# A change to a kernel

A Trainium2 kernel in raw Bass. Each change is traced through the code before it is run; then its result is given, and at the end why.

## The inputs

From the reference program:

~~~python
D_MODEL = 1024
BATCH = 1
SEQ = 128
DEPTH = 1
DEC_BATCH = 1
DEC_SEQ = 512
PAST_LEN = 256
GRID_W = 64
D_CONV = 512
CONV_K = 31
D_MLSTM = 512
N_HEADS = 4
HEAD_DIM = D_MLSTM // N_HEADS
CHUNK = 64
N_GROUPS = 4
EXPERTS_PER_GROUP = 4
N_EXPERTS = N_GROUPS * EXPERTS_PER_GROUP
TOP_K_IN_GROUP = 2
D_EXPERT = 256
N_ADA = 6
EPS = 1e-6
N_IN = 2 * D_CONV + 4 * D_MLSTM + 4 * N_HEADS + 2 * D_MODEL
kernel_name = 'hybrid_conv_mlstm_hmoe_diffusion_step'
_drawn_inputs = setup_inputs
def setup_inputs(seed: int = 0) -> dict:
    key = jax.random.key(seed)
    ks = jax.random.split(key, 32)
    nrm = lambda k, shape, s: jax.random.normal(k, shape, jnp.float32) * s
    D = D_MODEL
    f_bias = jnp.linspace(3.0, 6.0, N_HEADS, dtype=jnp.float32)
    gate_sel = jnp.array([0.0, 1.0], jnp.float32)[None, None, :, None]
    b_gates = nrm(ks[12], (DEPTH, 2, 2, N_HEADS), 0.1) + gate_sel * f_bias
    return {
        'x_prompt': nrm(ks[0], (BATCH, SEQ, D), 1.0),
        'x_sample': nrm(ks[1], (DEC_BATCH, DEC_SEQ, D), 1.0),
        'state_C': nrm(ks[2], (DEC_BATCH, DEPTH, 2, N_HEADS, HEAD_DIM, HEAD_DIM), 0.3),
        'state_n': nrm(ks[3], (DEC_BATCH, DEPTH, 2, N_HEADS, HEAD_DIM), 0.3),
        'state_m': nrm(ks[4], (DEC_BATCH, DEPTH, 2, N_HEADS), 0.5),
        'c': nrm(ks[5], (DEC_BATCH, D), 1.0),
        'c_ctx': nrm(ks[6], (D,), 1.0),
        'norm1_g': 1.0 + nrm(ks[7], (DEPTH, D), 0.05),
        'w_ada': nrm(ks[8], (DEPTH, D, N_ADA * D), 0.5 * D ** -0.5),
        'b_ada': nrm(ks[9], (DEPTH, N_ADA * D), 0.02),
        'w_in': nrm(ks[10], (DEPTH, D, N_IN), D ** -0.5),
        'b_in': nrm(ks[11], (DEPTH, N_IN), 0.02),
        'b_gates': b_gates,
        'w_dw': nrm(ks[13], (DEPTH, CONV_K, D_CONV), CONV_K ** -0.5),
        'b_dw': nrm(ks[14], (DEPTH, D_CONV), 0.02),
        'conv_ln_g': 1.0 + nrm(ks[15], (DEPTH, D_CONV), 0.05),
        'conv_ln_b': nrm(ks[16], (DEPTH, D_CONV), 0.02),
        'w_conv_out': nrm(ks[17], (DEPTH, D_CONV, D), D_CONV ** -0.5),
        'mlstm_hn_g': 1.0 + nrm(ks[18], (DEPTH, D_MLSTM), 0.05),
        'w_mlstm_out': nrm(ks[19], (DEPTH, D_MLSTM, D), D_MLSTM ** -0.5),
        'w_o': nrm(ks[20], (DEPTH, D, D), D ** -0.5),
        'norm2_g': 1.0 + nrm(ks[21], (DEPTH, D), 0.05),
        'w_rg': nrm(ks[22], (DEPTH, D, N_GROUPS), D ** -0.5),
        'b_rg': nrm(ks[23], (DEPTH, N_GROUPS), 0.01),
        'w_re': nrm(ks[24], (DEPTH, D, N_EXPERTS), D ** -0.5),
        'b_re': nrm(ks[25], (DEPTH, N_EXPERTS), 0.01),
        'w_e_gate': nrm(ks[26], (DEPTH, N_EXPERTS, D, D_EXPERT), D ** -0.5),
        'w_e_up': nrm(ks[27], (DEPTH, N_EXPERTS, D, D_EXPERT), D ** -0.5),
        'w_e_down': nrm(ks[28], (DEPTH, N_EXPERTS, D_EXPERT, D), D_EXPERT ** -0.5),
        'norm_final_g': 1.0 + nrm(ks[29], (D,), 0.05),
    }
def setup_inputs(seed=0):
    import zlib
    import numpy as np
    out = dict(_drawn_inputs(seed))
    spreads = {}
    factors = {'state_C': 8.0,
     'state_n': 8.0,
     'state_m': 8.0,
     'b_dw': 8.0,
     'conv_ln_g': 6.649,
     'conv_ln_b': 7.014,
     'mlstm_hn_g': 8.0,
     'norm2_g': 2.88,
     'b_rg': 8.0,
     'b_re': 7.197}
    for name, (base, spread) in spreads.items():
        noise = np.random.default_rng([zlib.crc32(name.encode()), seed]).standard_normal(out[name].shape)
        drawn = base * np.exp(spread * noise) if base else spread * noise
        out[name] = __import__('jax').numpy.asarray(drawn.astype(out[name].dtype))
    for name, factor in factors.items():
        out[name] = (out[name] * factor).astype(out[name].dtype)
    return out
~~~

## The kernel

This version passes the check below. Parts that the changes do not touch are left out, as marked.

~~~python
from contextlib import ExitStack
import concourse.bass as bass
from concourse import mybir
P = 128
D = 1024
KT = D // P
TP, TL = 128, 512
T = TP + TL
NT = T // P
HALF = T // 2
H, HD = 4, 128
DI = H * HD
# ... lines 13 to 22 left out
NE, GE, NG = 16, 4, 4
DE = 256
CAP = P
OVER = 9
NB = NE + OVER
NS = NB + NB % 2
FILL = (NS - NE) // 2
CH = 2048
RING = 4
# ... lines 32 to 38 left out
AX = mybir.AxisListType.X
MUL, ADD, SUB, MAX, MIN = ALU.mult, ALU.add, ALU.subtract, ALU.max, ALU.min
# ... lines 41 to 47 left out
    def z(kind, n, with_ada=True):
# ... lines 49 to 58 left out
    for kind, n in (("v", 2), ("k", 2), ("q", 2), ("gma", 4), ("o", 2)):
# ... lines 60 to 74 left out
    for kind, i in UNITS:
# ... lines 76 to 78 left out
        elif kind in ZKINDS:
# ... lines 80 to 91 left out
def build(nc, a, out):
    top = ExitStack()
    block_stack = ExitStack()
    def sem(name):
        return top.enter_context(nc.semaphore(name))
    def keep(name, shape, dt=F32):
# ... lines 98 to 103 stand in the diff
    ones = keep("ones", [P, P])
    onesb = keep("onesb", [P, P], BF16)
    mask = keep("mask", [P, 2, P], BF16)
# ... lines 107 to 115 left out
    rms = keep("rms", [P, 32])
    bqs = keep("bqs", [P, CT])
    lgs = keep("lgs", [P, CT])
    K = 1024
    spans = []
    def place(name, at, shape, dt=F32):
        with ExitStack() as s:
            if at:
                s.enter_context(nc.sbuf_tensor(f"gap_{name}", [P, int(at)], mybir.dt.uint8))
            t = s.enter_context(nc.sbuf_tensor(name, shape, dt))
        return t
    w_h = place("w_h", 138 * K, [P, RING, CH], F32R)
    w_l = place("w_l", 170 * K, [P, RING, CH], F32R)
    w_raw = place("w_raw", 170 * K, [P, RING, CH])
# ... lines 130 to 175 left out
    sgb = place("sgb", 40 * K, [P, KT, T])
    hmt = place("hmt", VT0, [P, H, T])
    ml = place("ml", 40 * K, [P, KT, T], F32R)
# ... lines 179 to 187 stand in the diff
    R0 = CV0 + 8 * K
    lg = place("lg", R0, [P, NT, 20])
    wr = place("wr", R0 + 512, [P, KT, 20])
    rb = place("rb", R0 + 1536, [P, 20])
    iota = place("iota", R0 + 2 * K, [P, P])
    upper = place("upper", R0 + 2560, [P, P], BF16)
    wgt = place("wgt", R0 + 3 * K, [P, NT, 2])
    row_i = place("row_i", R0 + 3 * K + 64, [P, NT, 2], I32)
# ... lines 196 to 211 stand in the diff
    down_raw = [place("down_raw0", 130 * K, [P, 1, CH]), place("down_raw1", 36 * K, [P, 1, CH])]
    xh = place("xh", 68 * K, [P, 2, KT, P], F32R)
    xl = place("xl", 76 * K, [P, 2, KT, P], F32R)
    xg = place("xg", 84 * K, [P, 2, D])
    yy = place("yy", 92 * K, [P, 2, D])
# ... lines 217 to 222 left out
    bg2 = place("bg2", R0 + 5 * K, [P, 2, D])
# ... lines 224 to 228 left out
    hsqr = place("hsqr", 76 * K, [P, D])
    plane = lambda n, w: r1[:, n, 0:NT * w].rearrange("p (t w) -> p t w", w=w)
    rexp = [plane(0, NG), plane(1, 1)]
    psum = top.enter_context(nc.psum_tensor("psum", [P, 8, 512], F32))
    flat = psum[:, :, :].rearrange("p b n -> p (b n)")
    x_in, vec_in, gw_in, late_in = sem("x_in"), sem("vec_in"), sem("gw_in"), sem("late_in")
# ... lines 235 to 251 left out
    mod_st = sem("mod_st")
# ... lines 253 to 268 left out
        sem(n) for n in ("hn_inv", "hn_rstd", "hn_scaled", "hn_pe", "hmt_done"))
    o_done = sem("o_done")
    conv_step, ln_pe, ln_cent, ln_sq, ln_inv, ln_rstd, ln_norm, ln_y = (
        sem(n) for n in ("conv_step", "ln_pe", "ln_cent", "ln_sq", "ln_inv", "ln_rstd", "ln_norm", "ln_y"))
    sga_done = sem("sga_done")
# ... lines 274 to 282 stand in the diff
        sem(n) for n in ("h2_ss", "h2_inv", "h2_rstd", "h2_dve", "h2_pe", "h2_ev", "lg_done", "lg_free"))
    h2_st = sem("h2_st")
    rt_x, rt_exp, rt_pe = sem("rt_x"), sem("rt_exp"), sem("rt_pe")
    picked, hots, tables = sem("picked"), sem("hots"), sem("tables")
    e_hi, e_lo, d_hi, d_lo, e_used = (sem(n) for n in ("e_hi", "e_lo", "d_hi", "d_lo", "e_used"))
# ... lines 288 to 291 left out
        sem(n) for n in ("gu_done", "sil_done", "act_done", "at_done", "a_hi", "a_lo", "dn_done"))
# ... lines 293 to 296 left out
        sem(n) for n in ("f_scaled", "f_both", "f_gated", "f_sum", "f_ss", "f_inv", "f_rstd", "f_out"))
# ... lines 298 to 305 left out
        if kind in WCOL:
            c = WCOL[kind] + i * 256
            return a["w_in"][0, :, c:c + 256].rearrange("(k p) n -> p k n", p=P)
        if kind in ("wc", "wm"):
# ... lines 310 to 320 left out
    def raw_landed(eng, g):
        eng.wait_ge(raw_in[g % RING], 16 * (g // RING + 1))
    VEC_IN = 16 * (len(VROWS) + 1)
    GATE_IN = 16 * 8 + 32
    def chunk_used(eng, g):
        kind, i = UNITS[g]
        if TILES_OF[g]:
            eng.wait_ge(z_done, TILES_OF[g][-1][0] + 1)
        elif kind in ("wc", "wm"):
            eng.wait_ge(ab_done, 8 * (i + 1))
        else:
            eng.wait_ge(wo_done, NT * (i + 1))
    def split_matmuls(pe, dst, pairs):
        n = 3 * len(pairs)
        k = 0
        for lh, ll, rh, rl in pairs:
            for left, right in ((lh, rh), (lh, rl), (ll, rh)):
# ... lines 338 to 359 stand in the diff
        col = lambda n: r1[:, n, 0:NT]
        over = lambda ap, w: ap.unsqueeze(2).to_broadcast([P, NT, w])
        desc = r1[:, 19, 0:NG]
        then(dve.tensor_scalar(desc, iota[:, 0:NG], -1.0, float(NG), MUL, ADD))
        def first_max(src, top, hot, t1, t2):
            then(dve.tensor_reduce(top, src, AX, MAX))
# ... lines 366 to 371 left out
        dve.tensor_tensor(rexp[0], gl, over(col(2), NG), SUB).then_inc(rt_x, 1)
        then(dve.tensor_tensor(four(6), el, plane(3, NG).unsqueeze(3).to_broadcast([P, NT, NG, GE]), MUL))
        then(dve.tensor_reduce(plane(7, GE), four(6).rearrange("p t g e -> p t e g"), AX, ADD))
        first_max(plane(7, GE), col(8), plane(9, GE), plane(4, GE), col(5))
        then(dve.scalar_tensor_tensor(out=plane(10, GE), in0=plane(9, GE), scalar=NEG, in1=plane(7, GE), op0=MUL, op1=ADD))
        first_max(plane(10, GE), col(11), plane(12, GE), plane(4, GE), col(5))
        dve.tensor_tensor(r1[:, 1, 0:NT], col(11), col(8), SUB).then_inc(rt_x, 1)
        for n, hot in ((13, 9), (14, 12)):
# ... lines 380 to 427 stand in the diff
        then(dve.tensor_reduce(over_e, orow[:, :, :], AX, ADD))
        then(dve.tensor_scalar(over_e, over_e, float(NE - 1), None, MIN))
        dve.tensor_copy(expert_i[:, 0:NE], iota[:, 0:NE])
        dve.tensor_copy(expert_i[:, NE:NS], over_e)
        odds, pairs = r1[:, 18, 0:(NS - NE) // 2], r1[:, 18, 8:9]
        then(dve.tensor_scalar(odds, iota[:, 0:NS - NE:2], incl[:, NE - 1:NE], None, ALU.is_lt))
# ... lines 434 to 437 left out
        then(dve.scalar_tensor_tensor(out=r1[:, 17, 0:NS], in0=r1[:, 16, NS:2 * NS], scalar=float(P), in1=r1[:, 16, 0:NS],
                                      op0=MUL, op1=ADD))
        dve.tensor_copy(slot_i[:, :], r1[:, 17, 0:NS]).then_inc(tables, 1)
    def pair_count(eng):
        eng.wait_ge(tables, 1)
        return eng.value_load(pairs_i[0:1, 0:1], min_val=0, max_val=(NS - NE) // 2) + NE // 2
    def over_pairs(eng, pairs, body):
        body(0, True, False)
        with eng.Fori(1, pairs - 1) as j:
# ... lines 447 to 452 stand in the diff
            pool.tensor_tensor(tick[:, n:n + 1], ap, ap, ADD)
        def gather(j, s, count):
            pool.tensor_copy(slot_b[:, s:s + 1], slot_i[:, bass.ds(count, 1)]).then_inc(slot_set, 1)
# ... lines 456 to 460 left out
        def body(j, first, last):
            for s in range(2):
# ... lines 463 to 468 left out
                pool.tensor_tensor(down_l[s][:, 0, :], down_raw[s][:, 0, :], down_h[:, s, :].bitcast(F32),
                                   SUB).then_inc(d_lo, 1)
# ... lines 471 to 476 left out
        for t in range(NT):
            for i, buf in enumerate((ya, yb)):
                pool.indirect_dma_start(out=buf[:, t, :], out_offset=None, in_=y_d,
                                        in_offset=bass.IndirectOffsetOnAxis(ap=row_i[:, t, i:i + 1], axis=0),
                                        bounds_check=NS * CAP - 1).then_inc(yg_in[t], 16)
# ... lines 482 to 487 left out
        for g, (kind, i) in enumerate(UNITS):
# ... lines 489 to 562 left out
    def _(pe):
        def turn(dst, src, n=P):
            return pe.transpose(dst, src, ident[0:n, 0:n])
# ... lines 566 to 693 left out
        for g, (kind, i) in enumerate(UNITS):
# ... lines 695 to 746 left out
        for half in range(2):
            g = UNIT_AT["wc", half]
            pe.wait_ge(lo_done, g - NRAW_ADA + 2)
            for m in range(4):
                for br in range(2):
# ... lines 752 to 758 left out
                    for k in range(4):
                        if half == 0 and m == 0:
                            pe.wait_ge(b_lo, 4 * br + k + 1)
                        cols = slice(k * 512 + m * P, k * 512 + (m + 1) * P)
                        hi, lo = w_h[:, slot, cols], w_l[:, slot, cols]
                        for x, (w, r) in enumerate(((hi, hh), (hi, hl), (lo, hh))):
                            for q in range(2):
# ... lines 766 to 782 stand in the diff
            for t in range(NT):
                n = NT * i + t
                if n >= 4:
                    pe.wait_ge(wo_free, n - 3)
                elif n < 2:
                    pe.wait_ge(ab_free, 16)
                for k in range(KT):
                    if i == 0 and t == 0:
                        pe.wait_ge(m_lo, k + 1)
                    l_hi, l_lo = mh[:, k, t * P:(t + 1) * P], ml[:, k, t * P:(t + 1) * P]
                    w_hi, w_lo = (w[:, g % RING, k * 256:(k + 1) * 256] for w in (w_h, w_l))
                    for x, (l, r) in enumerate(((l_hi, w_hi), (l_hi, w_lo), (l_lo, w_hi))):
# ... lines 795 to 819 stand in the diff
                pe.matmul(psum[:, 5, t * NE:(t + 1) * NE], onesb[:, :], picks[:, s, :], start=(s == 0), stop=False)
            pe.matmul(psum[:, 5, t * NE:(t + 1) * NE], upper[:, :], picks[:, t, :], start=(t == 0), stop=True)
        for t in range(NT):
            mm = pe.matmul(psum[:, 5, NT * NE:(NT + 1) * NE], onesb[:, :], picks[:, t, :], start=(t == 0),
                           stop=(t == NT - 1))
        mm.then_inc(rt_pe, 1)
        pe.wait_ge(hots, 1)
# ... lines 827 to 845 left out
        def down(s, b, first=False):
# ... lines 847 to 851 left out
                pe.wait_ge(y_dve, b)
            for q in range(2):
                cols = lambda w, j: w[:, j * D + q * 512:j * D + (q + 1) * 512]
# ... lines 855 to 862 stand in the diff
            for s in range(2):
                b = 2 * j + s
                start = first and s == 0
# ... lines 866 to 870 left out
                pe.wait_ge(e_lo, 2 * b + 2)
                pe.wait_ge(x_lo, 2 * b + 2)
                both = lambda w, k: w[:, :, k * DE:(k + 1) * DE]
                split_matmuls(pe, psum[:, s, :], [(xh[:, s, k, :], xl[:, s, k, :], both(wh, k), both(wl, k))
                                                  for k in range(KT)]).then_inc(gu_done, 1)
# ... lines 876 to 881 left out
    def _(act):
        def raw_hi(g):
            raw_landed(act, g)
            act.activation(w_h[:, g % RING, :], w_raw[:, g % RING, :], ACT.Copy).then_inc(hi_done, 1)
# ... lines 886 to 929 left out
        def turned(kind, h):
# ... lines 931 to 933 left out
            dst = vtok[:, h, :, 0:HD] if kind == "v" else ktok[:, h, :, :]
# ... lines 935 to 947 left out
        def state_share(ci, i):
            h, d = CHAINS[ci]
            n, c, col = NT * ci + i, chunk_order(d)[i], 4 * d + h
# ... lines 951 to 958 left out
        def chain(ci):
            h, d = CHAINS[ci]
            order = chunk_order(d)
            col = 4 * d + h
# ... lines 963 to 987 left out
        def evacuate(tile, kind, i):
# ... lines 989 to 994 left out
            bias = lambda base: vcol[:, base + i:base + i + 1]
# ... lines 996 to 1013 left out
            elif kind == "gate":
# ... lines 1015 to 1017 left out
                act.activation(halves(gz[0:64, 1, :]), pair(tile, slice(64, P)), ACT.Identity,
                               bias=gsum[:, 1:2]).then_inc(z_free, 1)
# ... lines 1020 to 1053 left out
            elif kind == "gmb":
                act.wait_ge(o_done, H)
                z(sgb[:, i, :], ACT.Sigmoid, V_BMB)
                if i == 0:
                    act.wait_ge(ln_cent, CT)
                    for c in range(CT):
                        if c >= 2:
                            act.wait_ge(ln_pe, c)
                        act.activation(lsq[:, c % 2, :], conv[:, accp(c), 0:YW], ACT.Square).then_inc(ln_sq, 1)
                if i == 3:
                    act.wait_ge(ln_inv, 1)
                    act.activation(lnr[:, :], lnr[:, :], ACT.Sqrt).then_inc(ln_rstd, 1)
                    for c in range(CT):
                        act.wait_ge(ln_norm, c + 1)
                        act.activation(conv[:, accp(c), 0:YW], conv[:, accp(c), 0:YW], ACT.Silu,
                                       bias=vcol[:, V_LB + c:V_LB + c + 1], scale=vcol[:, V_LG + c:V_LG + c + 1]).then_inc(ln_y, 1)
        for g, (kind, i) in enumerate(UNITS):
# ... lines 1071 to 1074 left out
            for t in INPUT_AT.get(g, ()):
                input_turned(t)
            if NRAW_ADA // 2 <= g < NRAW_ADA:
                for k in range(2 * g - NRAW_ADA, 2 * g - NRAW_ADA + 2):
# ... lines 1079 to 1084 stand in the diff
                for c in range(CT):
                    act.activation(hh[:, c, 0:TP], conv[:, accp(c), 0:TP], ACT.Copy)
                    act.activation(hh[:, c, TP:T].rearrange("p (r w) -> p r w", w=GW), lat(accp(c), U1 - U0), ACT.Copy).then_inc(b_hi, 1)
                for h in range(H):
# ... lines 1089 to 1120 stand in the diff
                act.activation(down_h[:, s, :], down_raw[s][:, 0, :], ACT.Copy).then_inc(d_hi, 1)
            else:
# ... lines 1123 to 1137 stand in the diff
            act.activation(src, src, ACT.Exp).then_inc(rt_exp, 1)
        def x_high(s, b, q, first=False):
            act.wait_ge(xt_done, 2 * b + q + 1)
            if not first:
                act.wait_ge(gu_done, b - 1)
            act.activation(xh[:, s, 4 * q:4 * q + 4, :], psum[:, 2 + q, :].rearrange("p (k n) -> p k n", k=4),
                           ACT.Copy).then_inc(x_hi, 1)
        def a_high(b, first=False):
# ... lines 1146 to 1148 left out
            act.activation(ah[:, :, :], psum[:, 4, 0:DE].rearrange("p (j n) -> p j n", j=2), ACT.Copy).then_inc(a_hi, 1)
        def y_left(s, j, b, first=False):
# ... lines 1151 to 1153 left out
            act.activation(yy[:, s, 0:512], psum[:, 5, :], ACT.Copy).then_inc(y_act, 1)
        def store_y(s, b):
            act.wait_ge(y_act, b + 1)
            act.wait_ge(y_dve, b + 1)
            act.dma_start(y_d[bass.ds(b * CAP, CAP), :], yy[:, s, :]).then_inc(y_st[s], 16)
# ... lines 1159 to 1200 left out
        for t in range(NT):
            act.wait_ge(f_out, t + 1)
            dst = out["y_prompt"][0] if t == 0 else out["y_sample"][0, (t - 1) * P:t * P, :]
# ... lines 1204 to 1208 left out
    def _(dve):
        steps = [0]
        def then(ins):
            steps[0] += 1
            ins.then_inc(dve_step, 1)
            dve.wait_ge(dve_step, steps[0])
# ... lines 1215 to 1231 left out
        for d in range(2):
            for f in range(2):
                dst = slice(64 * f + 32 * d, 64 * f + 32 * d + H)
# ... lines 1235 to 1237 left out
        for k in range(KT):
# ... lines 1239 to 1247 left out
            for v, cols in ((0, slice(0, TP)), (1, slice(TP, T))):
                ins = dve.tensor_scalar(xt[:, k, cols], xt[:, k, cols], sc1[:, k, v:v + 1], sh1[:, k, v:v + 1], MUL, ADD)
# ... lines 1250 to 1258 left out
        def conv_taps(*taps_of):
            for n in range(max(last - first for _, first, last in taps_of)):
                for c, first, last in taps_of:
# ... lines 1262 to 1266 left out
                    if k == 0:
                        if c >= 2:
                            dve.wait_ge(conv_step, last_tap[c - 2])
                        ins = dve.tensor_scalar(acc, src, w, vcol[:, V_BDW + c:V_BDW + c + 1], MUL, ADD)
# ... lines 1271 to 1295 left out
        then(dve.scalar_tensor_tensor(out=gz[0:64, 1, :], in0=gz[0:64, 1, :], scalar=0.0, in1=gz[0:64, 2, :], op0=MIN,
                                      op1=SUB))
        fwd = lambda n, a0, a1: gz[0:32, n, a0:a1]
        bwd = lambda n, a0, a1: gz[32:64, n, a1 - 1:(a0 - 1 if a0 else None):-1]
        for dirn in (fwd, bwd):
# ... lines 1301 to 1303 left out
            ins = dve.tensor_tensor_scan(dirn(3, TP, T), dirn(1, TP, T), dirn(0, TP, T), start, ADD, MAX)
# ... lines 1305 to 1331 left out
        def weigh(n):
# ... lines 1333 to 1339 left out
            ins = dve.tensor_tensor(pt[:, n % 2, :], st[:, c * P:(c + 1) * P], wt[:, n % 2, :], MUL)
            if i < NT - 1:
                ins = dve.tensor_scalar(kw[:, n % 2, :], ktok[:, h, c, :], wt[:, n % 2, last:last + 1], None, MUL)
            ins.then_inc(p_done, 1)
        for n in range(NSTEP):
# ... lines 1345 to 1360 left out
            else:
                dve.wait_ge(t_done, (NT - 1) * ci + i)
                ins = dve.tensor_tensor(num[:, c, :], psum[:, 6, 0:HD + 1], inter[:, :], ADD)
                if i < NT - 1:
                    before = cn0[:, ci % 2, :] if i == 1 else cn[:, i % 2, :]
                    ins = dve.scalar_tensor_tensor(out=cn[:, (i + 1) % 2, :], in0=before,
                                                   scalar=decay[:, ci, c:c + 1], in1=upd, op0=MUL, op1=ADD)
                ins.then_inc(num_done, 1)
            if i == NT - 1:
# ... lines 1370 to 1376 left out
                else:
                    for t in range(NT):
                        ins = dve.scalar_tensor_tensor(out=ktok[:, h, t, :], in0=num[:, t, 0:HD], scalar=dn[:, 2, t:t + 1],
# ... lines 1380 to 1386 left out
        dve.reciprocal(hrs[:, 1, :], hrs[:, 0, :]).then_inc(hn_inv, 1)
        dve.wait_ge(hn_rstd, 1)
        dve.tensor_tensor(heads, heads, hrs[:, 1, :].unsqueeze(2).to_broadcast([P, H * NT, HD]), MUL).then_inc(hn_scaled, 1)
# ... lines 1390 to 1397 left out
        for c in range(CT):
            dve.tensor_tensor(conv[:, accp(c), 0:YW], conv[:, accp(c), 0:YW], lnm[:, :], SUB).then_inc(ln_cent, 1)
        dve.wait_ge(ln_pe, 1 + CT)
        then(dve.tensor_scalar(two(lnr[:, :]), sums, 1.0 / DI, EPS, MUL, ADD))
        dve.reciprocal(lnr[:, :], lnr[:, :]).then_inc(ln_inv, 1)
# ... lines 1403 to 1405 left out
        for c in range(CT):
            dve.wait_ge(b_hi, c + 1)
            dve.tensor_tensor(hl[:, c, 0:TP], conv[:, accp(c), 0:TP], hh[:, c, 0:TP].bitcast(F32), SUB)
            dve.tensor_tensor(hl[:, c, TP:T].rearrange("p (r w) -> p r w", w=GW), lat(accp(c), U1 - U0),
                              hh[:, c, TP:T].bitcast(F32).rearrange("p (r w) -> p r w", w=GW), SUB).then_inc(b_lo, 1)
# ... lines 1411 to 1416 stand in the diff
            dve.tensor_tensor(ml[:, m, :], mrg[:, m % 2, 0, :], mh[:, m, :].bitcast(F32), SUB).then_inc(m_lo, 1)
        for m in range(KT):
            if m >= 2:
                merged_low(m - 2)
            for br, gate in enumerate((sga, sgb)):
# ... lines 1422 to 1424 left out
                dve.wait_ge(ab_done, n + 1)
                dve.tensor_tensor(two(mrg[:, m % 2, br, :]), psum[:, 2 * (n % 2):2 * (n % 2) + 2, 0:HALF],
                                  two(gate[:, m, :]), MUL).then_inc(ab_free, 1)
            dve.wait_ge(ab_free, 2 * m + 2)
# ... lines 1429 to 1449 stand in the diff
            dve.wait_ge(wo_done, n + 1)
            dve.tensor_tensor(tmp[:, n % 2, :], psum[:, n % 4, 0:256], bg1[:, v, cols], MUL).then_inc(wo_free, 1)
            dve.wait_ge(wo_free, n + 1)
            ins = dve.tensor_tensor(x2[:, t, cols], x2[:, t, cols], tmp[:, n % 2, :], ADD)
            ins.then_inc(x2_done if i == 3 else dve_step, 1)
# ... lines 1455 to 1458 left out
        for t in range(NT + 1):
            if t < NT:
                add_mixed(3 * NT + t)
            if t:
                m = t - 1
                v = min(m, 1)
                dve.wait_ge(h2_ss, m + 1)
                then(dve.tensor_scalar(rms[:, 24 + m:25 + m], rms[:, 16 + m:17 + m], 1.0 / D, EPS, MUL, ADD))
                dve.reciprocal(rms[:, 24 + m:25 + m], rms[:, 24 + m:25 + m]).then_inc(h2_inv, 1)
                dve.wait_ge(h2_rstd, m + 1)
                then(dve.scalar_tensor_tensor(out=h2[:, m, :], in0=x2[:, m, :], scalar=rms[:, 24 + m:25 + m],
                                              in1=bsc[:, v, :], op0=MUL, op1=MUL))
                dve.tensor_tensor(h2[:, m, :], h2[:, m, :], bsh[:, v, :], ADD).then_inc(h2_dve, 1)
        def w_lo(s, b, c):
# ... lines 1473 to 1483 stand in the diff
            dve.tensor_tensor(xl[:, s, 4 * q:4 * q + 4, :], psum[:, 2 + q, :].rearrange("p (k n) -> p k n", k=4),
                              xh[:, s, 4 * q:4 * q + 4, :].bitcast(F32), SUB).then_inc(x_lo, 1)
        def a_low(b):
            dve.wait_ge(a_hi, b + 1)
            dve.tensor_tensor(al[:, :, :], psum[:, 4, 0:DE].rearrange("p (j n) -> p j n", j=2), ah[:, :, :].bitcast(F32),
                              SUB).then_inc(a_lo, 1)
        def y_right(s, j, b, first=False):
# ... lines 1491 to 1493 left out
            dve.tensor_copy(yy[:, s, 512:D], psum[:, 6, :]).then_inc(y_dve, 1)
# ... lines 1495 to 1497 left out
        def body(j, first, last):
            for s in range(2):
# ... lines 1500 to 1511 left out
                if not (last and s == 1):
                    w_lo(1 - s, b + 1, 1)
                if not start:
                    y_right(1 - s, j if s else j - 1, b - 1, first)
# ... lines 1516 to 1521 stand in the diff
                dve.wait_ge(f_scaled, t + 1)
                dve.scalar_tensor_tensor(out=yo[:, t, :], in0=yb[:, t, :], scalar=wgt[:, t, 1:2], in1=ya[:, t, :],
                                         op0=MUL, op1=ADD).then_inc(f_both, 1)
                dve.wait_ge(f_both, t + 1)
                dve.tensor_tensor(yo[:, t, :], yo[:, t, :], bg2[:, v, :], MUL).then_inc(f_gated, 1)
            if t:
# ... lines 1528 to 1530 left out
                dve.reciprocal(rms[:, 8 + n:9 + n], rms[:, 8 + n:9 + n]).then_inc(f_inv, 1)
# ... lines 1532 to 1555 left out
~~~

## The check

Each version is built for the chip and then run in the instruction-level simulator with its race detector on. The run must end, and the outputs must be finite and agree with the reference within bounds. A version can fail by a data race, a semaphore race, a deadlock, NaN or inf, wrong values, a read of memory that it has not written, or a refusal by the build. The simulator fills memory that was never written with NaN and refuses most reads of bytes that still belong to an earlier tile.

## Change 1, to the kernel above

~~~diff
--- before.py
+++ after.py
@@ -98,6 +98,7 @@
         return top.enter_context(nc.sbuf_tensor(name, shape, dt))
     mod_d = nc.dram_tensor("mod_d", [4, 4 * D], F32, kind="Internal").ap()
     h2_d = nc.dram_tensor("h2_d", [T, D], F32, kind="Internal").ap()
+    mod2_d = nc.dram_tensor("mod2_d", [2, 4 * D], F32, kind="Internal").ap()
     y_d = nc.dram_tensor("y_d", [NS * CAP, D], F32, kind="Internal").ap()
     ident = keep("ident", [P, P])
     identb = keep("identb", [P, P], BF16)
@@ -179,9 +180,11 @@
     mh = place("mh", SG0, [P, KT, T], F32R)
     mrg = place("mrg", SM0, [P, 2, 2, T])
     x2 = place("x2", 0, [P, NT, D])
-    mk = place("mk", 20 * K, [5, 2, D])
-    g2n = place("g2n", 28 * K, [P, D])
-    tmp = place("tmp", 126 * K, [P, 2, 256])
+    mrow = place("mrow", 137 * K, [P, 4, 4 * D // P])
+    mbias = place("mbias", 137 * K + 512, [P, 4 * D // P])
+    mg2 = place("mg2", 137 * K + 640, [P, 4 * D // P])
+    tmp = place("tmp", 125 * K + 256, [P, 2, 256])
+    lgt = place("lgt", 127 * K + 256, [20, NT, P])
     bg1 = place("bg1", 60 * K, [P, 2, D])
     bsh = place("bsh", 68 * K, [P, 2, D])
     bsc = place("bsc", CV0, [P, 2, D])
@@ -196,16 +199,14 @@
     slot_i = place("slot_i", R0 + 3 * K + 128, [P, NS], I32)
     expert_i = place("expert_i", R0 + 4 * K + 640, [P, NS], I32)
     pairs_i = place("pairs_i", R0 + 4 * K + 768, [P, 1], I32)
-    sel5 = place("sel5", R0 + 3 * K + 320, [5, 2, P])
-    h2t = place("h2t", 40 * K, [P, 2, KT, P])
+    h2t = place("h2t", 130 * K, [P, 2, KT, P])
     r1 = place("r1", 48 * K, [P, 20, NT * NE])
     oa = place("oa", 56 * K, [P, 2, NT, P], BF16)
     ob = place("ob", 59 * K, [P, 2, NT, 2, NS], BF16)
-    obh = place("obh", 62 * K, [P, NT, NS])
+    obh = place("obh", 62 * K, [P, 2, NT, NS])
     orow = place("orow", 64 * K, [P, NS - NE, NE])
     picks = place("picks", 65 * K, [P, NT, NE], BF16)
     h2 = place("h2", 20 * K, [P, NT, D])
-    scol = place("scol", R0 + 4 * K + 512, [5, 2])
     tokcol = place("tokcol", R0 + 4 * K + 576, [P, 1])
     down_h = place("down_h", 20 * K, [P, 2, CH], F32R)
     down_l = [place("down_l0", 130 * K, [P, 1, CH], F32R), place("down_l1", 36 * K, [P, 1, CH], F32R)]
@@ -274,9 +275,9 @@
     b_hi, b_lo = sem("b_hi"), sem("b_lo")
     ab_done, ab_free = sem("ab_done"), sem("ab_free")
     m_sum, m_hi, m_lo = sem("m_sum"), sem("m_hi"), sem("m_lo")
-    gb_in = [sem(f"gb_in{i}") for i in range(2)]
-    gb_pe, gb_free, gb_dve = sem("gb_pe"), sem("gb_free"), sem("gb_dve")
-    bsc_done = sem("bsc_done")
+    mrow_in, mrow_done, mod2_st = sem("mrow_in"), sem("mrow_done"), sem("mod2_st")
+    mod_in, gate2_in = sem("mod_in"), sem("gate2_in")
+    lgt_pe, lgt_done = sem("lgt_pe"), sem("lgt_done")
     x2_in, x2_done = sem("x2_in"), sem("x2_done")
     wo_done, wo_free = sem("wo_done"), sem("wo_free")
     h2_ss, h2_inv, h2_rstd, h2_dve, h2_pe, h2_ev, lg_done, lg_free = (
@@ -338,22 +339,23 @@
                 mm = pe.matmul(dst, left, right, start=(k == 0), stop=(k == n - 1))
                 k += 1
         return mm
-    def load_mod(eng, j):
-        if j >= 2:
-            eng.wait_ge(gb_pe, 4 * (j - 1))
-        eng.dma_start(mk[0:4, j % 2, :], mod_d[:, j * D:(j + 1) * D]).then_inc(gb_in[j % 2], 16)
-        eng.dma_start(mk[4:5, j % 2, :], a["b_ada"][0:1, (j + 2) * D:(j + 3) * D]).then_inc(gb_in[j % 2], 16)
+    def load_mod(eng, j, dst, landed):
+        for v in range(2):
+            eng.dma_start(dst[:, v, :], mod2_d[v:v + 1, j * D:(j + 1) * D].to_broadcast([P, D])).then_inc(landed, 16)
     def h2_out(act, t):
         act.wait_ge(h2_dve, t + 1)
         act.dma_start(h2_d[t * P:(t + 1) * P, :], h2[:, t, :]).then_inc(h2_st, 16)
         for n in range(t, NS - NE, NT):
             act.dma_start(y_d[(NE + n) * CAP:(NE + n + 1) * CAP, :], h2[:, t, :]).then_inc(y_st[n % 2], 16)
         if t >= 2:
-            act.wait_ge(lg_done, t - 1)
+            act.wait_ge(lgt_pe, t - 1)
         for q in range(2):
             act.wait_ge(h2_pe, 2 * t + q + 1)
             act.activation(h2t[:, t % 2, 4 * q:4 * q + 4, :],
-                           psum[:, (2 * t + q) % 4, :].rearrange("p (k n) -> p k n", k=4), ACT.Copy).then_inc(h2_ev, 1)
+                           psum[:, 5 + q, :].rearrange("p (k n) -> p k n", k=4), ACT.Copy).then_inc(h2_ev, 1)
+    def logits_out(act, t):
+        act.wait_ge(lgt_pe, t + 1)
+        act.activation(lgt[:, t, :], psum[0:20, 4, 0:P], ACT.Copy).then_inc(lgt_done, 1)
     def routing(dve, then):
         four = lambda n: r1[:, n, 0:80].rearrange("p (t g e) -> p t g e", t=NT, g=NG)
         full = lambda n: r1[:, n, 0:80].rearrange("p (t e) -> p t e", t=NT)
@@ -380,48 +382,52 @@
             then(dve.tensor_tensor(four(n), plane(3, NG).unsqueeze(3).to_broadcast([P, NT, NG, GE]),
                                    plane(hot, GE).unsqueeze(2).to_broadcast([P, NT, NG, GE]), MUL))
         dve.tensor_tensor(picks[:, :, :], full(13), full(14), ADD).then_inc(picked, 1)
-        dve.wait_ge(rt_exp, 2)
-        then(dve.tensor_reduce(col(5), rexp[0], AX, ADD))
-        then(dve.reciprocal(col(5), col(5)))
-        then(dve.tensor_scalar(col(4), r1[:, 1, 0:NT], 1.0, None, ADD))
-        then(dve.reciprocal(col(4), col(4)))
-        then(dve.tensor_tensor(wgt[:, :, 0], col(4), col(5), MUL))
-        then(dve.tensor_tensor(wgt[:, :, 1], wgt[:, :, 0], r1[:, 1, 0:NT], MUL))
         dve.wait_ge(rt_pe, 1)
-        pos, q, cnt, ov, incl, base, blk, s = full(2), full(6), r1[:, 7, 0:NE], r1[:, 8, 0:NE], r1[:, 9, 0:NE], r1[:, 10, 0:NE], full(11), full(12)
-        then(dve.tensor_copy(pos, psum[:, 5, 0:NT * NE].rearrange("p (t e) -> p t e", t=NT)))
-        then(dve.tensor_copy(cnt, psum[:, 5, NT * NE:(NT + 1) * NE]))
-        then(dve.tensor_scalar(q, pos, float(CAP), None, ALU.is_ge))
-        then(dve.tensor_scalar(ov, cnt, float(CAP), None, ALU.is_gt))
+        rf = r1[:, :, :].rearrange("p a b -> p (a b)")
+        W = NT * NE
+        pc, qc = rf[:, 6 * W:7 * W + NE], rf[:, 8 * W:9 * W + NE]
+        tok = lambda ap: ap[:, 0:W].rearrange("p (t e) -> p t e", t=NT)
+        pos, q, ov = tok(pc), tok(qc), qc[:, W:W + NE]
+        incl, base, blk, place_in = r1[:, 10, 0:NE], r1[:, 10, NE:2 * NE], full(11), full(12)
+        then(dve.tensor_copy(pc, psum[:, 5, 0:W + NE]))
+        then(dve.tensor_scalar(pc[:, W:W + NE], pc[:, W:W + NE], -1.0, None, ADD))
+        then(dve.tensor_scalar(qc, pc, float(CAP), None, ALU.is_ge))
         for k in range(2, -(-T // CAP)):
-            then(dve.scalar_tensor_tensor(out=q, in0=pos, scalar=float(k * CAP), in1=q, op0=ALU.is_ge, op1=ADD))
-            then(dve.scalar_tensor_tensor(out=ov, in0=cnt, scalar=float(k * CAP), in1=ov, op0=ALU.is_gt, op1=ADD))
+            then(dve.scalar_tensor_tensor(out=qc, in0=pc, scalar=float(k * CAP), in1=qc, op0=ALU.is_ge, op1=ADD))
         then(dve.tensor_tensor_scan(incl, ones[:, 0:NE], ov, 0.0, MUL, ADD))
         then(dve.tensor_tensor(base, incl, ov, SUB))
         then(dve.scalar_tensor_tensor(out=base, in0=base, scalar=float(NE - 1), in1=iota[:, 0:NE], op0=ADD, op1=SUB))
         wide = lambda ap: ap.unsqueeze(1).to_broadcast([P, NT, NE])
         then(dve.tensor_tensor(blk, q, wide(base), ADD))
-        then(dve.tensor_scalar(full(15), q, 0.0, None, ALU.is_gt))
-        then(dve.tensor_tensor(blk, blk, full(15), MUL))
+        then(dve.scalar_tensor_tensor(out=blk, in0=q, scalar=0.0, in1=blk, op0=ALU.is_gt, op1=MUL))
         then(dve.tensor_tensor(blk, blk, wide(iota[:, 0:NE]), ADD))
-        then(dve.scalar_tensor_tensor(out=s, in0=q, scalar=-float(CAP), in1=pos, op0=MUL, op1=ADD))
-        for i, hot in enumerate((13, 14)):
-            then(dve.tensor_tensor(full(15), full(hot), blk, MUL))
-            then(dve.tensor_reduce(col(16), full(15), AX, ADD))
-            then(dve.tensor_tensor(full(15), full(hot), s, MUL))
-            then(dve.tensor_reduce(col(17), full(15), AX, ADD))
-            then(dve.scalar_tensor_tensor(out=col(18), in0=col(16), scalar=float(CAP), in1=col(17), op0=MUL, op1=ADD))
-            then(dve.tensor_copy(row_i[:, :, i], col(18)))
-            then(dve.tensor_tensor(oa[:, i, :, :], iota[:, :].unsqueeze(1).to_broadcast([P, NT, P]), over(col(17), P),
-                                   ALU.is_equal))
-            then(dve.tensor_tensor(obh[:, :, :], iota[:, 0:NS].unsqueeze(1).to_broadcast([P, NT, NS]), over(col(16), NS),
-                                   ALU.is_equal))
-            then(dve.tensor_scalar(ob[:, i, :, 0, :], obh[:, :, :], tokcol[:, :], None, MUL))
-            ins = dve.tensor_tensor(ob[:, i, :, 1, :], obh[:, :, :], over(iota[:, 0:NT], NS), MUL)
-            if i == 0:
-                then(ins)
+        then(dve.scalar_tensor_tensor(out=place_in, in0=q, scalar=-float(CAP), in1=pos, op0=MUL, op1=ADD))
+        hots2 = r1[:, 13:15, :].rearrange("p i (t e) -> p i t e", t=NT)
+        prod = r1[:, 15:17, :].rearrange("p i (t e) -> p i t e", t=NT)
+        both = lambda ap: ap.unsqueeze(1).to_broadcast([P, 2, NT, NE])
+        pair_of = lambda n: r1[:, n, 0:2 * NT].rearrange("p (i t) -> p i t", i=2)
+        then(dve.tensor_tensor(prod, hots2, both(blk), MUL))
+        then(dve.tensor_reduce(pair_of(2), prod, AX, ADD))
+        then(dve.tensor_tensor(prod, hots2, both(place_in), MUL))
+        then(dve.tensor_reduce(pair_of(4), prod, AX, ADD))
+        flat2 = lambda n, w: r1[:, n, 0:2 * NT].unsqueeze(2).to_broadcast([P, 2 * NT, w])
+        dve.tensor_tensor(oa[:, :, :, :].rearrange("p i t n -> p (i t) n"), iota[:, :].unsqueeze(1).to_broadcast([P, 2 * NT, P]),
+                          flat2(4, P), ALU.is_equal)
+        then(dve.tensor_tensor(obh[:, :, :, :].rearrange("p i t n -> p (i t) n"),
+                               iota[:, 0:NS].unsqueeze(1).to_broadcast([P, 2 * NT, NS]), flat2(2, NS), ALU.is_equal))
+        dve.tensor_scalar(ob[:, :, :, 0, :], obh[:, :, :, :], tokcol[:, :], None, MUL)
+        for i in range(2):
+            ins = dve.tensor_tensor(ob[:, i, :, 1, :], obh[:, i, :, :], over(iota[:, 0:NT], NS), MUL)
         ins.then_inc(hots, 1)
-        dve.wait_ge(hots, 1)
+        then(dve.scalar_tensor_tensor(out=pair_of(6), in0=pair_of(2), scalar=float(CAP), in1=pair_of(4), op0=MUL, op1=ADD))
+        dve.tensor_copy(row_i[:, :, :].rearrange("p t i -> p i t"), pair_of(6))
+        dve.wait_ge(rt_exp, 2)
+        then(dve.tensor_reduce(col(7), rexp[0], AX, ADD))
+        then(dve.reciprocal(col(7), col(7)))
+        then(dve.tensor_scalar(col(8), r1[:, 1, 0:NT], 1.0, None, ADD))
+        then(dve.reciprocal(col(8), col(8)))
+        then(dve.tensor_tensor(wgt[:, :, 0], col(7), col(8), MUL))
+        then(dve.tensor_tensor(wgt[:, :, 1], wgt[:, :, 0], r1[:, 1, 0:NT], MUL))
         over_e = r1[:, 17, 0:NS - NE]
         then(dve.tensor_tensor(orow[:, :, :], iota[:, 0:NS - NE].unsqueeze(2).to_broadcast([P, NS - NE, NE]),
                                incl.unsqueeze(1).to_broadcast([P, NS - NE, NE]), ALU.is_ge))
@@ -447,6 +453,9 @@
             body(j, False, False)
         body(pairs - 1, False, True)
     def experts_pool(pool):
+        for c in range(2):
+            pool.wait_ge(e_hi, c + 1)
+            pool.tensor_tensor(w_l[:, c, :], w_raw[:, c, :], w_h[:, c, :].bitcast(F32), SUB).then_inc(e_lo, 1)
         pool.wait_ge(h2_st, 16 * NT)
         pairs = pair_count(pool)
         def carry(n, ap):
@@ -766,17 +775,21 @@
                                 mm = pe.matmul(psum[:, p + q, 0:HALF], w, r[:, 4 * br + k, q * HALF:(q + 1) * HALF],
                                                start=(k == 0 and x == 0), stop=(k == 3 and x == 2))
                     mm.then_inc(ab_done, 1)
-        def broadcast(j):
-            pe.wait_ge(gb_in[j % 2], 32 * (j // 2 + 1))
-            pe.wait_ge(gb_dve, 1)
-            if j:
-                pe.wait_ge(gb_free, 4 * j)
-            for v in range(2):
-                for q in range(2):
-                    pe.matmul(psum[:, 4 + 2 * v + q, :], sel5[:, v, :], mk[:, j % 2, q * 512:(q + 1) * 512],
-                              start=True, stop=True).then_inc(gb_pe, 1)
-        for j in range(4):
-            broadcast(j)
+        def route(t):
+            pe.wait_ge(h2_dve, t + 1)
+            for q in range(2):
+                if t:
+                    pe.wait_ge(h2_ev, 2 * t + q - 1)
+                for k in range(4):
+                    mm = turn(psum[:, 5 + q, k * P:(k + 1) * P], h2[:, t, (4 * q + k) * P:(4 * q + k + 1) * P])
+                mm.then_inc(h2_pe, 1)
+            pe.wait_ge(h2_ev, 2 * t + 2)
+            pe.wait_ge(late_in, 16 * 5)
+            if t:
+                pe.wait_ge(lgt_done, t)
+            for k in range(KT):
+                mm = pe.matmul(psum[0:20, 4, 0:P], wr[:, k, :], h2t[:, t % 2, k, :], start=(k == 0), stop=(k == KT - 1))
+            mm.then_inc(lgt_pe, 1)
         for i in range(4):
             g = UNIT_AT["wo", i]
             pe.wait_ge(lo_done, g - NRAW_ADA + 1)
@@ -795,25 +808,14 @@
                         mm = pe.matmul(psum[:, n % 4, 0:256], l, r, start=(k == 0 and x == 0),
                                        stop=(k == KT - 1 and x == 2))
                 mm.then_inc(wo_done, 1)
+                if i == 3 and t >= 2:
+                    route(t - 2)
+        route(NT - 2)
+        route(NT - 1)
+        pe.wait_ge(lgt_done, NT)
         for t in range(NT):
-            pe.wait_ge(h2_dve, t + 1)
-            for q in range(2):
-                n = 2 * t + q
-                if n >= 4:
-                    pe.wait_ge(h2_ev, n - 3)
-                elif n == 0:
-                    pe.wait_ge(wo_free, 4 * NT)
-                for k in range(4):
-                    mm = turn(psum[:, n % 4, k * P:(k + 1) * P], h2[:, t, (4 * q + k) * P:(4 * q + k + 1) * P])
-                mm.then_inc(h2_pe, 1)
-            pe.wait_ge(h2_ev, 2 * t + 2)
-            if t == 0:
-                pe.wait_ge(gb_free, 16)
-            else:
-                pe.wait_ge(lg_free, t)
-            for k in range(KT):
-                mm = pe.matmul(psum[:, 4, 0:20], h2t[:, t % 2, k, :], wr[:, k, :], start=(k == 0), stop=(k == KT - 1))
-            mm.then_inc(lg_done, 1)
+            mm = turn(psum[:, 7, t * 20:(t + 1) * 20], lgt[:, t, :], 20)
+        mm.then_inc(lg_done, 1)
         pe.wait_ge(picked, 1)
         for t in range(NT):
             for s in range(t):
@@ -855,8 +857,6 @@
                 mm = split_matmuls(pe, psum[:, 5 + q, :],
                                    [(ah[:, j, :], al[:, j, :], cols(wh, j), cols(wl, j)) for j in range(2)])
             mm.then_inc(e_used, 1)
-        pe.wait_ge(h2_ev, 2 * NT)
-        pe.wait_ge(gb_free, 16)
         turn_x(0, 0, 0)
         pairs = pair_count(pe)
         def body(j, first, last):
@@ -1079,6 +1079,10 @@
                     act.wait_ge(h_mod, k + 1)
                     act.activation(hh[:, k, :], xt[:, k, :], ACT.Copy).then_inc(h_hi, 1)
             if (kind, i) == ("wc", 0):
+                act.wait_ge(mod_st, 16 * 16)
+                act.dma_start(mrow[:, :, :], mod_d.rearrange("v (p c) -> p v c", p=P)).then_inc(mrow_in, 16)
+                act.dma_start(mbias[:, :], a["b_ada"][0, 2 * D:6 * D].rearrange("(p c) -> p c", p=P)).then_inc(mrow_in, 16)
+                act.dma_start(mg2[64:96, :], a["norm2_g"][0].rearrange("(p c) -> p c", p=32)).then_inc(mrow_in, 16)
                 act.wait_ge(ln_y, CT)
                 act.wait_ge(o_done, H)
                 act.wait_ge(z_done, len(TILES))
@@ -1089,32 +1093,29 @@
                     act.activation(hh[:, CT + h, :], hmt[:, h, :], ACT.Copy).then_inc(b_hi, 1)
             if kind == "wc":
                 raw_hi(g + 3)
+            if (kind, i) == ("wc", 0):
+                act.wait_ge(mrow_done, 1)
+                act.dma_start(mod2_d.rearrange("v (p c) -> p v c", p=P), mrow[:, 0:2, :]).then_inc(mod2_st, 16)
+                act.wait_ge(mod2_st, 16)
+                act.wait_ge(b_lo, 8)
+                for j, dst in enumerate((bg1, bsh, bsc)):
+                    load_mod(act, j, dst, mod_in)
+            if kind == "wc":
                 for m in range(4 * i, 4 * i + 4):
                     act.wait_ge(m_sum, m + 1)
                     act.activation(mh[:, m, :], mrg[:, m % 2, 0, :], ACT.Copy).then_inc(m_hi, 1)
                 if i == 1:
                     act.wait_ge(ab_done, 16)
                     act.wait_ge(m_lo, KT)
-                    act.wait_ge(mod_st, 16 * 16)
-                    for j in range(2):
-                        load_mod(act, j)
+                    load_mod(act, 3, bg2, gate2_in)
                     for t in range(NT):
                         src = a["x_prompt"][0] if t == 0 else a["x_sample"][0, (t - 1) * P:t * P, :]
                         act.dma_start(x2[:, t, :], src).then_inc(x2_in, 16)
-                    act.dma_start(g2n[:, :], a["norm2_g"][0:1, :].to_broadcast([P, D])).then_inc(late_in, 16)
                     act.dma_start(gfb[:, :], a["norm_final_g"].rearrange("(o n) -> o n", o=1).to_broadcast([P, D])).then_inc(late_in, 16)
                     act.dma_start(wr[:, :, 0:NG], a["w_rg"][0].rearrange("(k p) n -> p k n", p=P)).then_inc(late_in, 16)
                     act.dma_start(wr[:, :, NG:20], a["w_re"][0].rearrange("(k p) n -> p k n", p=P)).then_inc(late_in, 16)
                     act.dma_start(rb[:, 0:NG], a["b_rg"][0:1, :].to_broadcast([P, NG])).then_inc(late_in, 16)
                     act.dma_start(rb[:, NG:20], a["b_re"][0:1, :].to_broadcast([P, NE])).then_inc(late_in, 16)
-            if (kind, i) == ("wm", 1):
-                for j, dst in enumerate((bg1, bsh, bsc, bg2)):
-                    for n in range(4):
-                        act.wait_ge(gb_pe, 4 * j + n + 1)
-                        act.activation(dst[:, n // 2, (n % 2) * 512:(n % 2 + 1) * 512], psum[:, 4 + n, :], ACT.Copy,
-                                       bias=1.0 if j == 2 else 0.0).then_inc(gb_free, 1)
-                    if j < 2:
-                        load_mod(act, j + 2)
         def w_hi(s, j, c):
             if c == 2:
                 act.wait_ge(down_in[s], 16 * j + 16)
@@ -1123,15 +1124,19 @@
                 g = G0 + 2 * s + c
                 act.wait_ge(raw_in[g % RING], 16 * (g // RING + 1) + 16 * j)
                 act.activation(w_h[:, 2 * s + c, :], w_raw[:, 2 * s + c, :], ACT.Copy).then_inc(e_hi, 1)
-        for t in range(NT):
-            act.wait_ge(x2_done, t + 1)
-            act.activation(hsqr[:, :], x2[:, t, :], ACT.Square, accum_out=rms[:, 16 + t:17 + t]).then_inc(h2_ss, 1)
-            act.wait_ge(h2_inv, t + 1)
-            act.activation(rms[:, 24 + t:25 + t], rms[:, 24 + t:25 + t], ACT.Sqrt).then_inc(h2_rstd, 1)
-        for t in range(NT):
-            h2_out(act, t)
-        for c in range(2):
-            w_hi(0, 0, c)
+        for t in range(NT + 2):
+            if t < 2:
+                w_hi(0, 0, t)
+            else:
+                if t >= 3:
+                    logits_out(act, t - 3)
+                h2_out(act, t - 2)
+            if t < NT:
+                act.wait_ge(x2_done, t + 1)
+                act.activation(hsqr[:, :], x2[:, t, :], ACT.Square, accum_out=rms[:, 16 + t:17 + t]).then_inc(h2_ss, 1)
+                act.wait_ge(h2_inv, t + 1)
+                act.activation(rms[:, 24 + t:25 + t], rms[:, 24 + t:25 + t], ACT.Sqrt).then_inc(h2_rstd, 1)
+        logits_out(act, NT - 1)
         for n in range(2):
             act.wait_ge(rt_x, n + 1)
             src = rexp[n]
@@ -1411,6 +1416,12 @@
         for h in range(H):
             dve.wait_ge(b_hi, CT + h + 1)
             dve.tensor_tensor(hl[:, CT + h, :], hmt[:, h, :], hh[:, CT + h, :].bitcast(F32), SUB).then_inc(b_lo, 1)
+        dve.wait_ge(mrow_in, 16 * 3)
+        then(dve.tensor_tensor(mrow[:, 0:2, :], mrow[:, 0:2, :], mrow[:, 2:4, :], ADD))
+        then(dve.tensor_tensor(mrow[:, 0:2, :], mrow[:, 0:2, :], mbias[:, :].unsqueeze(1).to_broadcast([P, 2, 4 * D // P]), ADD))
+        dve.scalar_tensor_tensor(out=mrow[64:96, 0:2, :], in0=mrow[64:96, 0:2, :], scalar=1.0,
+                                 in1=mg2[64:96, :].unsqueeze(1).to_broadcast([32, 2, 4 * D // P]),
+                                 op0=ADD, op1=MUL).then_inc(mrow_done, 1)
         dve.wait_ge(sga_done, 1)
         def merged_low(m):
             dve.wait_ge(m_hi, m + 1)
@@ -1429,21 +1440,12 @@
             dve.tensor_tensor(mrg[:, m % 2, 0, :], mrg[:, m % 2, 0, :], mrg[:, m % 2, 1, :], ADD).then_inc(m_sum, 1)
         merged_low(KT - 2)
         merged_low(KT - 1)
-        for v in range(2):
-            then(dve.tensor_tensor(scol[:, v:v + 1], ident[0:5, v:v + 1], ident[0:5, v + 2:v + 3], ADD))
-            then(dve.tensor_tensor(scol[:, v:v + 1], scol[:, v:v + 1], ident[0:5, 4:5], ADD))
-            ins = dve.tensor_scalar(sel5[:, v, :], ones[0:5, :], scol[:, v:v + 1], None, MUL)
-        ins.then_inc(gb_dve, 1)
-        dve.wait_ge(gb_free, 12)
-        dve.wait_ge(late_in, 16 * 6)
-        for v in range(2):
-            ins = dve.tensor_tensor(bsc[:, v, :], bsc[:, v, :], g2n[:, :], MUL)
-        then(ins)
         then(dve.tensor_tensor_scan(iota[:, :], ones[:, :], ones[:, :], -1.0, MUL, ADD))
         then(dve.tensor_tensor(tmp[:, 0, 0:P], ident[:, :], iota[:, :], MUL))
         then(dve.tensor_reduce(tokcol[:, :], tmp[:, 0, 0:P], AX, ADD))
         then(dve.tensor_scalar(upper[:, :], iota[:, :], tokcol[:, :], None, ALU.is_gt))
         dve.wait_ge(x2_in, 16 * NT)
+        dve.wait_ge(mod_in, 16 * 6)
         def add_mixed(n):
             i, t = n // NT, n % NT
             v, cols = min(t, 1), slice(i * 256, (i + 1) * 256)
@@ -1473,11 +1475,10 @@
             dve.wait_ge(e_hi, 2 * b + c + 1)
             dve.tensor_tensor(w_l[:, 2 * s + c, :], w_raw[:, 2 * s + c, :], w_h[:, 2 * s + c, :].bitcast(F32),
                               SUB).then_inc(e_lo, 1)
-        for t in range(NT):
-            dve.wait_ge(lg_done, t + 1)
-            dve.tensor_tensor(lg[:, t, :], psum[:, 4, 0:20], rb[:, :], ADD).then_inc(lg_free, 1)
-        w_lo(0, 0, 0)
-        w_lo(0, 0, 1)
+        dve.wait_ge(late_in, 16 * 5)
+        dve.wait_ge(lg_done, 1)
+        then(dve.tensor_tensor(lg[:, :, :], psum[:, 7, 0:NT * 20].rearrange("p (t n) -> p t n", t=NT),
+                               rb[:, :].unsqueeze(1).to_broadcast([P, NT, 20]), ADD))
         routing(dve, then)
         def x_low(s, b, q):
             dve.wait_ge(x_hi, 2 * b + q + 1)
@@ -1516,6 +1517,7 @@
         over_pairs(dve, pairs, body)
         a_low(2 * pairs - 1)
         y_right(1, pairs - 1, 2 * pairs - 1)
+        dve.wait_ge(gate2_in, 32)
         for t in range(NT + 1):
             if t < NT:
                 v = min(t, 1)
~~~

### Trace

1. The hunks in order.
- `mod2_d` DRAM [2, 4096] is added.
- `mk`, `g2n`, `sel5` and `scol` go. `mrow`, `mbias`, `mg2` arrive at 137K, `tmp` moves to 125K+256, `lgt` is new at 127K+256, `h2t` moves from 40K to 130K, and `obh` doubles.
- Semaphores `gb_*` and `bsc_done` go; `mrow_*`, `mod2_st`, `mod_in`, `gate2_in`, `lgt_*` come.
- `load_mod` becomes a broadcast DMA from `mod2_d`.
- `h2_out` uses banks 5 and 6; `logits_out` reads bank 4.
- `routing` is fused over both picks, with new `r1` planes.
- Pool takes the first two `w_l` subtractions.
- PE: `broadcast` goes, `route(t)` runs inside the last `wo` unit, and logits are turned into bank 7.
- ACT: `mrow` traffic in `wc` 0, and the merged tail loop.
- DVE: `mrow` sums, a single `lg` add, and a final `gate2_in` wait.

2. Arithmetic of the modulation. The old selector summed rows v, v+2 and the bias row. The new code adds `mrow[:, 2:4, :]` and `mbias` to rows 0:2. With 32 columns per partition, columns 2048..3071 sit on partitions 64..95, which is j=2, and `mg2[64:96, :]` holds `norm2_g` there. (x+1)*g replaces the old bias 1.0 and multiply by `g2n`. The values agree, and start partition 64 is shared by all operands.

3. Writers before reads. ACT waits `mod_st` 256, issues three DMAs on `mrow_in`, and DVE waits 48, the full total. `mrow_done` then gates the store, `mod2_st` 16 gates the six loads, and `mod_in` 96 gates DVE. The Trainium skill says only the full count means the data has landed; every wait here is the full count. `bg2` uses its own `gate2_in`, 32, waited before the final loop.

4. Can `wc` 0 lock up? ACT waits `mrow_done` only after issuing all eight `b_hi` copies; DVE needs those eight and `mrow_in`, which ACT issued earlier. No cycle. The `mod_st` wait moved earlier; the stores that feed it are left out, though they belong to ada units preceding `wc`.

5. Does the early load of `bg1` (60K..76K with `bsh`) and `bsc` (CV0) hit live data? ACT waits `b_lo` 8, after which `conv` and `hmt` have had their last DVE read. `sgb` and `ml` end at 60K exactly (40K + 8*640*4 bytes). VT0, CV0 and the homes of `hh` and `hl` are in left-out lines, so this cannot be closed further.

6. Tail schedule, first trips. PE does `wo` (3,0), (3,1), (3,2), then `route(0)`, which waits `h2_dve` 1. DVE at t=1 has n=16, needs `wo_done` 17, already given; it scales row 0 with ACT's Square 0. ACT t=0 does `w_hi`, Square 0; t=1 `w_hi`, Square 1, whose `h2_inv` 2 needs `wo_done` 18, given before `route(0)`. ACT t=2 runs `h2_out(0)` and feeds `h2_ev`. Middle, t=4: ACT does `logits_out(1)`, `h2_out(2)`, Square 4; PE does `wo` (3,4), `route(2)`. Last: ACT t=6 does `logits_out(3)`, `h2_out(4)`, then `logits_out(4)`; PE `route(4)` waits `lgt_done` 4. No cycle appears.

7. Slots and banks in `route`. Bank 5+q of row t-1 was evacuated at `h2_ev` 2t+q-1, the value waited. `h2t[:, t % 2]` is rewritten after `lgt_pe` t-1, the matmul of row t-2. Bank 4 waits `lgt_done` t. `wo` keeps banks 0..3, so it never meets 4..7. The final turn uses `ident` 20 by 20 into columns t*20 of bank 7, 100 columns. Bank 5 for `picks` comes after `h2_ev` 10.

8. Removed `pe.wait_ge(h2_ev, 2 * NT)` before `turn_x`: banks 2 and 3 were last read by `add_mixed`, which precedes `hots` on the DVE, and PE waits `hots`. Closed. `late_in` now has five DMAs, and both printed waits say 16*5.

9. Ring weights. `w_hi(0,0,0)` waits for the raw load of unit G0; the slot's previous user is a `wo` unit finished early, as `chunk_used` expresses. Pool then writes `w_l`, an F32R output it already writes for `down_l`.

10. Can `e_lo` 2 be met by one Pool and one DVE increment? PE also waits `x_lo` 2b+2. `x_lo` needs gathered tokens, and Pool issues the gather after the two subtractions. Each Q7 core is FIFO, so the second subtraction completes before the later `slot_set` copy does. DVE's `w_lo` order in `body` is partly left out; PE's pair of waits covers the data of Pool's two subtractions.

11. Routing planes. `pc` is planes 6 plus 16 words of 7; `qc` planes 8 plus 16 of 9. `incl` and `base` share plane 10, columns 0..15 and 16..31. `blk` 11, `place_in` 12, picks 13 and 14, `prod` 15 and 16. Results land in 2 and 4. `rexp` 0 and 1 are untouched until the later `rt_exp` wait. `col(7)` and `col(8)` overwrite `pc` and `qc` after their last use. Shifting the count by -1 turns is_gt into is_ge exactly for integers. The one-shot copy reads 96 columns of bank 5.

12. Unwaited writes. `oa` carries no increment, but `hots` sits on a later DVE instruction after a `then`; the Trainium skill gives that queue as strict FIFO. `row_i` is likewise covered by `tables`. `pair_of` is ordered (i, t) and `row_i` is viewed as i, t, so they match. `obh` takes 2*5*26*4 = 1040 bytes from 62K, below `orow` at 64K.

13. Overlap of `h2t` (130K..138K) with `down_raw0` at the same place. `mrow` ends before `h2t` begins, since `mod_in` precedes `h2`. The first down load is in left-out lines; if it waits on `tables` it follows all reads of `h2t`, and if it is an earlier prefetch it would race. `lgt` ends at 127K+256+2560, below 130K.

14. Weighing: nothing printed fails. The riskiest new access is `h2t` at 130K beside `down_raw0`, closed by PE's `lgt_done` chain into `tables` provided the load follows it. A data race there is the main alternative; a pass is the forecast.

Verdict before the run: it passes the check (chance of passing: 70 in 100).

### Result

The version passed the check.

## Why change 1 passed

A near version deadlocked:

~~~text
DeadlockException: Deadlock detected!
simulate(): machine quiescent with 18 timeline(s) still parked — deadlock:
  core 0 I-159: parked on SemWait { wait: SyncWait { sync_type: semaphore, id: 190, ant_name: Some("wo_done"), wait_mode: sem_ge_imm, wait_value: Some(20), wait_reg: None }, receive_overhead_ns: 0 }
  core 0 I-430: parked on SemWait { wait: SyncWait { sync_type: semaphore, id: 200, ant_name: Some("h2_st"), wait_mode: sem_ge_imm, wait_value: Some(80), wait_reg: None }, receive_overhead_ns: 8 }
[cut]
~~~

From that version to this one:

~~~diff
--- before.py
+++ after.py
@@ -1125,18 +1125,16 @@
                 act.wait_ge(raw_in[g % RING], 16 * (g // RING + 1) + 16 * j)
                 act.activation(w_h[:, 2 * s + c, :], w_raw[:, 2 * s + c, :], ACT.Copy).then_inc(e_hi, 1)
-        for t in range(NT):
-            act.wait_ge(x2_done, t + 1)
-            act.activation(hsqr[:, :], x2[:, t, :], ACT.Square, accum_out=rms[:, 16 + t:17 + t]).then_inc(h2_ss, 1)
-            act.wait_ge(h2_inv, t + 1)
-            act.activation(rms[:, 24 + t:25 + t], rms[:, 24 + t:25 + t], ACT.Sqrt).then_inc(h2_rstd, 1)
+        for t in range(NT + 2):
             if t < 2:
                 w_hi(0, 0, t)
             else:
+                if t >= 3:
+                    logits_out(act, t - 3)
                 h2_out(act, t - 2)
-            if t >= 3:
-                logits_out(act, t - 3)
-        for t in (NT - 2, NT - 1):
-            h2_out(act, t)
-            logits_out(act, t - 1)
+            if t < NT:
+                act.wait_ge(x2_done, t + 1)
+                act.activation(hsqr[:, :], x2[:, t, :], ACT.Square, accum_out=rms[:, 16 + t:17 + t]).then_inc(h2_ss, 1)
+                act.wait_ge(h2_inv, t + 1)
+                act.activation(rms[:, 24 + t:25 + t], rms[:, 24 + t:25 + t], ACT.Sqrt).then_inc(h2_rstd, 1)
         logits_out(act, NT - 1)
         for n in range(2):
~~~

The place most exposed is the interlocked tail of PE, ACT and DVE. PE runs `route(t - 2)` inside the last `wo` unit, and `pe.wait_ge(h2_ev, 2 * t + 2)` stops it until ACT has evacuated both banks. For every row m but the last, DVE signals `h2_inv` only after `add_mixed(3 * NT + m + 1)`, so `h2_inv` 3 needs `wo_done` 19.

In the near version ACT at t=2 did Square 2 and waited `h2_inv` 3 before `h2_out(act, 0)`. PE gives `wo_done` 19 only after `route(0)`, which waits `h2_ev` 2 from that same `h2_out`. The three engines form a cycle.

The passing order calls `h2_out(act, t - 2)` first and only then waits `h2_inv`. `h2_out(0)` needs `h2_dve` 1 and `h2_pe` 2, both reachable with `wo_done` 18.

The message agrees. `h2_st` at 80 is Pool's wait, `16 * NT`, reached only after `e_hi` 2, so ACT had passed t=1. By the printed code DVE would stop at 19; the wait for 20 is likely a loader's `eng.wait_ge(wo_done, NT * (i + 1))` with i=3. Both lines show consequences; the three waits of the cycle are not in the printed part of the message. The deciding rule comes from the code.

The trace in hindsight. The forecast was right. Step 6 decided it: it ran `route(0)` against ACT's tail and found no cycle. It gave `h2_inv` 2 its `wo_done` 18, but stopped before the tightest link, `h2_inv` 3 needing `wo_done` 19 after `route(0)`, and skipped ACT's trips 3 and 5. Step 14 instead named `h2t` as the riskiest access.

Steps 4, 5, 9, 10 and 13 rested partly on left-out lines: the `mod_st` stores, VT0 and CV0 with the homes of `hh` and `hl`, the raw loader, the middle of the DVE `body`, and the first down load. The pass settles those doubts for the simulator's checks; on a chip they are not run.

To carry over. When work of a later stage is interleaved into another engine's loop, list for each wait the loop trip that supplies it, on every engine, and check that the evacuation an engine owes comes before its wait on a later trip.
